# A change to a kernel

A Trainium2 kernel in raw Bass. Each change is traced through the code before it is run; then its result is given, and at the end why.

## The inputs

From the reference program:

~~~python
D_MODEL = 1024
BATCH = 1
SEQ = 512
DEPTH = 2
D_FF = 2816
LN_EPS = 1e-5
RMS_EPS = 1e-6
DEEPNORM_ALPHA = (2 * DEPTH) ** 0.25
DEEPNORM_BETA = (8 * DEPTH) ** -0.25
HALF_STEP = 0.5
N_EVEN = (DEPTH + 1) // 2
N_ODD = DEPTH // 2
NEG = -1e30
BIG = 1e9
ALIBI_MAX_BIAS = 8.0
MLA_HEADS = 8
MLA_Q_RANK = 384
MLA_KV_RANK = 256
MLA_NOPE = 64
MLA_ROPE = 32
MLA_V = 64
ROPE_THETA = 10000.0
MLA_BLOCK = 128
NSA_HEADS = 8
NSA_KV_GROUPS = 2
NSA_HEADS_PER_GROUP = NSA_HEADS // NSA_KV_GROUPS
NSA_HEAD_DIM = 64
CMP_LEN = 32
CMP_STRIDE = 16
CMP_HIDDEN = 256
SEL_BLOCK = 64
SEL_TOPK = 16
WIN = 512
NSA_CHUNK = SEL_BLOCK
DIL_PATTERNS = ((128, 1), (512, 4), (2048, 16))
DIL_GROUPS = 3
DIL_HEADS_PER_GROUP = 4
DIL_HEAD_DIM = 128
DIL_CHUNK = 128
DIL_MAX_WIN = 2048
NSA_KV_WIDTH = NSA_KV_GROUPS * NSA_HEAD_DIM
EVEN_SPLITS = (MLA_Q_RANK, MLA_KV_RANK, MLA_ROPE, NSA_HEADS * NSA_HEAD_DIM) + (NSA_KV_WIDTH,) * 6 + (3 * NSA_HEADS,)
EVEN_IN = sum(EVEN_SPLITS)
~~~

The reference program's inputs, by name, type and shape:

~~~text
x: float32 [1, 512, 1024]
positions: int32 [1, 512]
ln1_g: float32 [2, 1024]
ln1_b: float32 [2, 1024]
ffn1_w_gate: float32 [2, 1024, 2816]
ffn1_w_up: float32 [2, 1024, 2816]
ffn1_w_down: float32 [2, 2816, 1024]
mix_in_even: float32 [1, 1024, 1976]
mla_q_norm: float32 [1, 384]
mla_kv_norm: float32 [1, 256]
mla_w_uq: float32 [1, 384, 768]
mla_w_uk: float32 [1, 256, 512]
mla_w_uv: float32 [1, 256, 512]
nsa_cmp_pos: float32 [1, 32, 64]
nsa_cmp_k_w1: float32 [1, 2048, 256]
nsa_cmp_k_w2: float32 [1, 256, 64]
nsa_cmp_v_w1: float32 [1, 2048, 256]
nsa_cmp_v_w2: float32 [1, 256, 64]
mix_out_even: float32 [1, 1024, 1024]
mix_in_odd: float32 [1, 1024, 4608]
mix_out_odd: float32 [1, 512, 1024]
ln2_g: float32 [2, 1024]
ln2_b: float32 [2, 1024]
ffn2_w_gate: float32 [2, 1024, 2816]
ffn2_w_up: float32 [2, 1024, 2816]
ffn2_w_down: float32 [2, 2816, 1024]
ln3_g: float32 [2, 1024]
ln3_b: float32 [2, 1024]
~~~

## The kernel

This version passes the check below. Parts that the changes do not touch are left out, as marked.

~~~python
from contextlib import ExitStack
import numpy as np
import concourse.bass as bass
from concourse import mybir
F32 = mybir.dt.float32
F32R = mybir.dt.float32r
I32 = mybir.dt.int32
ACT = mybir.ActivationFunctionType
ALU = mybir.AluOpType
AX = mybir.AxisListType
P = 128
D_MODEL, SEQ, DEPTH, D_FF = 1024, 512, 2, 2816
KD = D_MODEL // P
KF = D_FF // P
TT = SEQ // P
ALPHA = (2 * DEPTH) ** 0.25
LN_EPS, RMS_EPS = 1e-5, 1e-6
BIG = 1e30
H = 8
Q_RANK, KV_RANK, NOPE, ROPE = 384, 256, 64, 32
KQ, KV = Q_RANK // P, KV_RANK // P
MLA_SCALE = (NOPE + ROPE) ** -0.5
DH = 64
NSA_SCALE = DH ** -0.5
NC = SEQ // 16 - 1
# ... lines 26 to 28 left out
DG, DHEADS = 3, 4
# ... lines 30 to 32 left out
C_INVD, C_RMS_EPS, C_FREQ, C_TURN, C_PHASE = range(5)
# ... lines 34 to 36 left out
PI2_C = float(2 * np.pi - PI2_A - PI2_B)
PI_SAFE = float(np.nextafter(np.float32(np.pi), np.float32(0)))
class Store:
    pass
RAW, SPLIT = 4, 2
UNIT = KD * P
LEAD = SPLIT
# ... lines 44 to 50 stand in the diff
VG = 2 * 2 * DH + 24
# ... lines 52 to 58 stand in the diff
U_EVEN = len(FFN_W)
U_ODD = 3 * len(FFN_W) + EVEN_UNITS
N_UNITS = len(WIDTH)
LN_OF_FFN = (0, 2, 3, 5)
GU_STEPS = KF // 2
DN_STEPS = 2
DN_UNITS = 12
def load_unit(sp, t, u, src, width, d=0):
    sp.wait_ge(t.units_split, d + (u + 1))
    sp.dma_start(t.raw[:, u % RAW, :width], src).then_inc(t.raw_landed[u % RAW], 16)
def split_hi(act, t, u, d=0):
    if u >= N_UNITS:
        return
    act.wait_ge(t.raw_landed[u % RAW], d * (16 // RAW) + 16 * (u // RAW + 1))
    act.wait_ge(t.units_used, d + (u + 1))
    act.activation(t.whi[:, u % SPLIT, :WIDTH[u]], t.raw[:, u % RAW, :WIDTH[u]],
                   ACT.Copy).then_inc(t.units_hi, 1)
def split_lo(dve, t, u, d=0):
    if u >= N_UNITS:
        return
    dve.wait_ge(t.units_hi, d + (u + 1))
    dve.tensor_tensor(t.wlo[:, u % SPLIT, :WIDTH[u]], t.raw[:, u % RAW, :WIDTH[u]],
                      t.whi[:, u % SPLIT, :WIDTH[u]].bitcast(F32), ALU.subtract
                      ).then_inc(t.units_split, 1)
def split_ready(pe, t, u, d=0):
    pe.wait_ge(t.units_split, d + (RAW + u + 1))
def used(eng, t, u, d=0):
    eng.wait_ge(t.units_used, d + (SPLIT + u + 1))
def product3(pe, out, wh, wl, xh, xl, start, stop):
    pe.matmul(out, wl, xh, start=start, stop=False)
    pe.matmul(out, wh, xl, start=False, stop=False)
    return pe.matmul(out, wh, xh, start=False, stop=stop)
def ffn_sync(sp, t, f):
# ... lines 92 to 97 left out
    with sp.Fori(0, DN_STEPS) as i:
        for j in range(DN_UNITS):
            m, part = divmod(j, 3)
            row = t.w_down[f][bass.ds(4 * i + m, 1)].rearrange("a p n -> p (a n)")
            at, w = DN_STARTS[part] * P, DN_BLOCKS[part] * P
            load_unit(sp, t, u0 + 2 * KF + j, row[:, at:at + w], w, DN_UNITS * i)
def first_pair(pe, t, u0, banks, x_ready):
    split_ready(pe, t, u0 + 1)
    for k in range(KD):
        pe.wait_ge(x_ready, k + 1)
        b = slice(k * P, k * P + P)
        for j in range(2):
# ... lines 110 to 112 left out
            if k == KD - 1:
                last.then_inc(t.units_used, 1)
def ffn_tensor(pe, t, f, x_ready):
    u0, ln = U_FFN[f], LN_OF_FFN[f]
    pe.sem_inc(t.h_mul[f], 2)
    pe.sem_inc(t.z_done[ln], 2)
    def gate_up(j, i):
# ... lines 120 to 127 left out
        last.then_inc(t.units_used, 1)
# ... lines 129 to 135 left out
    with pe.Fori(0, DN_STEPS) as i:
        for j in range(DN_UNITS):
            m, part = divmod(j, 3)
            split_ready(pe, t, u1 + j, DN_UNITS * i)
            if part == 0:
                pe.wait_ge(t.z_done[ln], 4 * i + (m + 1))
# ... lines 142 to 149 left out
            last.then_inc(t.units_used, 1)
# ... lines 151 to 226 left out
def norm_tensor(pe, t, ln):
# ... lines 228 to 237 left out
    pe.wait_ge(t.z_done[ln], KD + 2)
# ... lines 239 to 241 left out
    for n, (b, src) in enumerate(((7, t.zsum), (6, t.sq))):
        pe.wait_ge(t.diag, TT * 2 * ln + TT * (n + 1))
        pe.matmul(t.bank[b][:, :], t.ones[:, :], src[:, :], start=True, stop=True).then_inc(t.maps, 1)
def norm_scalar(act, t, ln):
# ... lines 246 to 248 left out
    act.wait_ge(t.z_done[ln], KD + 2)
    act.activation(t.sq[:, :], t.xt[:, KD - 1, :], ACT.Square).then_inc(t.last_sq, 1)
# ... lines 251 to 253 left out
    for k in range(KD) if ln < 5 else ():
        act.wait_ge(t.norm_b, KD * ln + k + 1)
        act.activation(t.xh[:, k, :], t.norm_tmp[k % 2][:, :], ACT.Identity,
                       bias=t.gains[:, 2 * which + 1, layer, k:k + 1],
                       scale=t.gains[:, 2 * which, layer, k:k + 1]).then_inc(t.x_hi[ln], 1)
def norm_vector(dve, t, ln):
# ... lines 260 to 265 left out
    dve.tensor_tensor(t.stats[:, :], t.part_stats[:, :], t.bank[7][:, 0:8], ALU.add).then_inc(c, 1)
    dve.wait_ge(c, 6 * ln + 2)
    dve.tensor_tensor(t.mu2[:, :], t.stats[:, 0:4], t.stats[:, 0:4], ALU.mult).then_inc(c, 1)
# ... lines 269 to 272 left out
    dve.reciprocal(t.rstd[:, :], t.std[:, :]).then_inc(c, 1)
    dve.wait_ge(c, 6 * ln + 5)
    for i in range(TT):
        dve.tensor_scalar(t.zsum[:, i * P:i * P + P], t.ident[:, :], t.rstd[:, i:i + 1], None,
                          ALU.mult).then_inc(t.diag, 1)
    dve.scalar_tensor_tensor(t.nmr[:, :], t.stats[:, 0:4], -1.0, t.rstd[:, :], ALU.mult,
                             ALU.mult).then_inc(c, 1)
    dve.wait_ge(c, 6 * ln + 6)
    for i in range(TT):
        dve.tensor_scalar(t.sq[:, i * P:i * P + P], t.ident[:, :], t.nmr[:, i:i + 1], None,
                          ALU.mult).then_inc(t.diag, 1)
    which, layer = ln % 3, ln // 3
    for k in range(KD + 2):
        if k < KD:
            dve.wait_ge(t.maps, 2 * ln + 1)
            dve.tensor_tensor(t.xt[:, k, :], t.xt[:, k, :], t.bank[7][:, :], ALU.mult).then_inc(t.norm_a, 1)
        if 1 <= k <= KD:
# ... lines 290 to 296 left out
            dve.tensor_tensor(t.norm_tmp[n % 2][:, :], t.xt[:, n, :], t.bank[6][:, :],
                              ALU.add).then_inc(t.norm_b, 1)
        if k >= 2:
            n = k - 2
            dve.wait_ge(t.norm_b, KD * ln + n + 1)
            dve.tensor_scalar(t.xt[:, n, :], t.norm_tmp[n % 2][:, :], t.gains[:, 2 * which, layer, n:n + 1],
                              t.gains[:, 2 * which + 1, layer, n:n + 1], ALU.mult,
                              ALU.add).then_inc(t.norm_c, 1)
# ... lines 305 to 310 left out
def out_proj_tile(pe, t, ln, m, wh, wl, oh, ol, tiles, o_ready):
    pe.wait_ge(t.z_done[ln], m + 1)
    pe.wait_ge(o_ready[0], o_ready[1])
    for k in range(tiles):
        b = slice(k * P, k * P + P)
        last = product3(pe, t.bank[4 + m % 2][:, :], wh[:, b], wl[:, b], oh[:, k, :], ol[:, k, :],
                        k == 0, k == tiles - 1)
    return last
def mixer_residual(dve, t, ln, m):
    dve.scalar_tensor_tensor(t.xt[:, m, :], t.xt[:, m, :], ALPHA, t.bank[4 + m % 2][:, :],
                             ALU.mult, ALU.add).then_inc(t.z_done[ln], 1)
T_BANKS = 2
PT_SLOTS = 4
def plan_items(raw_items):
    fill = chunk = 0
    items = []
    for n, it in enumerate(raw_items):
        runs, col = [], 0
        for q, k, d, coef, width in it["runs"]:
            at = 0
            while at < width:
                w = min(width - at, 512 - col % 512)
                runs.append((fill + col // 512, col % 512, col, w, q, k[:, at:at + w], d[:, at:at + w], coef))
                at, col = at + w, col + w
        fills = range(fill, fill + -(-col // 512))
        fill = fills[-1] + 1
        chunks, c0 = [], 0
        for b in range(0, len(it["blocks"]), 4):
            part = it["blocks"][b:b + 4]
            cols, here = c0, []
            for w, v in part:
                here.append((cols, w, v))
                cols += w
            chunks.append((chunk, b, here))
            chunk, c0 = chunk + 1, cols
        item = Store()
# ... lines 347 to 352 stand in the diff
    for f in it.fills:
        if f >= len(a.score):
            pe.wait_ge(a.scores_read, f - len(a.score) + 1)
        runs = [r for r in it.runs if r[0] == f]
        for _, bc, _, w, q, k, _, _ in runs:
            last = pe.matmul(a.score[f % len(a.score)][:, bc:bc + w], q, k, start=True, stop=True)
        last.then_inc(a.scores_ready, 1)
def turn_tensor(pe, a, it, c):
    chunk, _, blocks = it.chunks[c]
    pe.wait_ge(a.probs_ready, it.n + 1)
    if chunk >= T_BANKS:
        pe.wait_ge(a.pt_ready, chunk - T_BANKS + 1)
    for j, (col, w, _) in enumerate(blocks):
        last = pe.transpose(a.turn[chunk % T_BANKS][0:w, j * P:j * P + P],
                            a.s[:, it.n % a.slots, col:col + w], a.ident[:, :])
    last.then_inc(a.turned, 1)
def values_tensor(pe, a, it, c):
# ... lines 370 to 376 stand in the diff
                         a.pt[0:w, chunk % PT_SLOTS, j * P:j * P + P],
                         start=it.first and b0 + j == 0, stop=it.last and b0 + j == it.n_blocks - 1)
    last.then_inc(a.values_done, 1)
def attention_tensor(pe, a, items):
    for it in items[:a.lead]:
        scores_tensor(pe, a, it)
    behind = []
    for it in items:
        if it.n + a.lead < len(items):
            scores_tensor(pe, a, items[it.n + a.lead])
        for c in range(len(it.chunks)):
            turn_tensor(pe, a, it, c)
            behind.append((it, c))
            if len(behind) > 2:
# ... lines 391 to 470 stand in the diff
        s = a.s[:, it.n % a.slots, 0:it.width]
        g.wait_ge(a.inv_ready, 2 * (it.n + 1))
        g.tensor_scalar(s, s, a.inv[:, c], 1.0, ALU.mult, ALU.mult).then_inc(a.probs_ready, 1)
KPE, XCMP, KSW, QN, VSW, HCMP, UK, KC, VC, UV, UQ = 5, 6, 10, 12, 16, 20, 24, 28, 29, 30, 34
RMS_AFTER = 8
def emptied(n):
    return n + 1 if n < HCMP else n + 1 - (UK - HCMP)
def even_sync(sp, t):
    e = t.even
    for u in range(EVEN_UNITS):
        if u < VSW:
            src = t.ev_in[u]
        elif u < 19:
            src = t.ev_vg[:, VG_TILES[u - VSW][0] * VG:VG_TILES[u - VSW][1] * VG]
        elif u < 27:
            src = t.ev_w1[u - 19]
        elif u < 29:
            src = (t.ev_uk, t.ev_uv)[u - 27]
        elif u < 33:
            src = t.ev_uq[u - 29]
        else:
            src = t.ev_out[u - 33]
# ... lines 493 to 498 left out
def even_tensor(pe, t, x_ready):
    e = t.even
    def tile(n):
        if HCMP <= n - 4 < UK:
            pe.wait_ge(e.gelu, n - 3 - HCMP)
        elif n >= 4:
            pe.wait_ge(e.evac, emptied(n - 4))
        return t.bank[n % 4]
    def unit(u):
        split_ready(pe, t, U_EVEN + u)
        s = (U_EVEN + u) % SPLIT
        return t.whi[:, s, :], t.wlo[:, s, :]
    first_pair(pe, t, U_EVEN, t.bank[0:2], x_ready)
    for u in range(2, EVEN_IN_UNITS):
# ... lines 513 to 527 left out
        last.then_inc(t.units_used, 1)
# ... lines 529 to 534 left out
    for kind in range(2):
        for m in range(2):
            bank = tile(HCMP + 2 * kind + m)
            for half in range(2):
# ... lines 539 to 545 left out
                last.then_inc(t.units_used, 1)
    wh, wl = unit(27)
    for m in range(4):
        bank = tile(UK + m)
# ... lines 550 to 554 left out
        last.then_inc(e.tile_done if m < 3 else t.units_used, 1)
    bank = tile(KC)
    pe.wait_ge(e.gelu, 4)
    for m in range(2):
        last = pe.matmul(bank[:, 0:NB], t.w2k[:, m, :], e.gel[:, 0, m, :], start=m == 0, stop=m == 1)
    last.then_inc(e.tile_done, 1)
    bank = tile(VC)
# ... lines 562 to 565 left out
    last.then_inc(e.tile_done, 1)
    wh, wl = unit(28)
    for i in range(TT):
        bank = tile(UV + i)
# ... lines 570 to 573 left out
        last.then_inc(e.tile_done if i < TT - 1 else t.units_used, 1)
    for v in range(UQ_UNITS):
        wh, wl = unit(29 + v)
        for hh in range(2):
# ... lines 578 to 583 left out
            last.then_inc(t.units_used if hh else e.tile_done, 1)
    pe.wait_ge(e.evac, emptied(UQ + H - 1))
    pe.wait_ge(e.k_rot, H)
    attention_tensor(pe, e, e.items)
    pe.sem_inc(t.z_done[1], 2)
    for m in range(KD):
        wh, wl = unit(33 + m)
        out_proj_tile(pe, t, 1, m, wh, wl, t.xh, t.xl, KD, (e.o_ready, KD)).then_inc(t.units_used, 1)
def even_vector(dve, t):
    e = t.even
    def rope(bank, tab, out):
        dve.tensor_tensor(e.ra[64:96, :], bank[64:96, :], tab[64:96, :], ALU.mult).then_inc(e.rope, 1)
        dve.tensor_tensor(e.rb[64:96, :], bank[96:128, :], tab[96:128, :], ALU.mult).then_inc(e.rope, 1)
# ... lines 597 to 599 left out
    def empty(n, last):
        last.then_inc(e.evac, 1)
    for u in range(EVEN_UNITS - KD):
        split_lo(dve, t, U_EVEN + u + LEAD)
        if u < EVEN_IN_UNITS:
# ... lines 605 to 618 left out
            if u < VSW:
                last.then_inc(e.evac, 1)
            for i in range(TT) if u == EVEN_IN_UNITS - 1 else ():
                dve.tensor_copy(e.vn[:, :, i, :], t.bank[i][:, 0:2 * P].rearrange("p (a n) -> p a n", a=2))
                dve.tensor_copy(e.gate[:, i * 24:i * 24 + 24], t.bank[i][:, 2 * P:VG]).then_inc(e.evac, 1)
            if u in (RMS_AFTER + 1, RMS_AFTER + 2):
                r = u - RMS_AFTER - 1
                dve.wait_ge(e.rms_std, r + 1)
                dve.reciprocal(e.rs[:, r, :], e.rs[:, r, :]).then_inc(e.rms_inv, 1)
            if u == RMS_AFTER + 4:
                dve.wait_ge(e.rms_inv, 2)
                for x in range(KV + KQ):
                    dve.scalar_tensor_tensor(e.craw[:, x, :], e.craw[:, x, :], t.rms_g[:, x:x + 1],
                                             e.rs[:, 0 if x < KV else 1, :], ALU.mult,
                                             ALU.mult).then_inc(e.c_full, 1)
# ... lines 634 to 643 left out
        elif u == 27:
            dve.wait_ge(e.gate_exp, 1)
            dve.tensor_scalar(e.gate[:, :], e.gate[:, :], 1.0, None, ALU.add).then_inc(e.gate_step, 1)
            dve.wait_ge(e.gate_step, 1)
            dve.reciprocal(e.gate[:, :], e.gate[:, :]).then_inc(e.gate_step, 1)
            dve.wait_ge(e.gate_step, 2)
            dve.tensor_scalar(e.gate[:, 0:H], e.gate[:, 0:H], t.cmp_valid[:, 0:1], None,
                              ALU.mult).then_inc(e.gate_step, 1)
            for m in range(4):
                if m < 3:
                    dve.wait_ge(e.tile_done, m + 1)
# ... lines 655 to 657 left out
                dve.tensor_copy(e.kt[0:64, 2 * m + 1, :], t.bank[(UK + m) % 4][64:128, :]).then_inc(e.evac, 1)
            dve.wait_ge(e.tile_done, 4)
            dve.tensor_copy(e.kc[:, :], t.bank[KC % 4][:, 0:NB]).then_inc(e.evac, 1)
            dve.wait_ge(e.tile_done, 5)
            dve.tensor_copy(e.vc[0:NC, :], t.bank[VC % 4][0:NC, 0:2 * DH]).then_inc(e.evac, 1)
        elif u == 28:
            for i in range(TT):
                if i < TT - 1:
                    dve.wait_ge(e.tile_done, 6 + i)
                else:
                    used(dve, t, U_EVEN + u)
                dve.tensor_copy(e.vm[:, i, :], t.bank[(UV + i) % 4][:, :]).then_inc(e.evac, 1)
        elif u >= 29:
            for h in (2 * (u - 29), 2 * (u - 29) + 1):
                bank = t.bank[(UQ + h) % 4]
                if h % 2:
                    used(dve, t, U_EVEN + u)
                else:
                    dve.wait_ge(e.tile_done, 9 + h // 2)
                dve.tensor_scalar(e.qt[0:64, h, :], bank[0:64, :], MLA_SCALE, None, ALU.mult)
                dve.wait_ge(e.evac, emptied(UQ + h - 1))
                rope(bank, t.rope_q, e.qt[64:96, h, :]).then_inc(e.evac, 1)
# ... lines 680 to 686 stand in the diff
        mixer_residual(dve, t, 1, m)
def even_scalar(act, t):
    e = t.even
    for u in range(EVEN_UNITS - KD):
        split_hi(act, t, U_EVEN + u + LEAD)
        if 1 <= u <= KV + KQ:
            x = u - 1
            act.wait_ge(e.evac, x + 1)
# ... lines 695 to 697 left out
        if u == RMS_AFTER:
            for r in range(2):
                act.wait_ge(e.rms_sum, (KV, KV + KQ)[r])
                act.activation(e.rs[:, r, :], t.bank[4 + r][:, :], ACT.Sqrt,
                               bias=t.cst[:, C_RMS_EPS:C_RMS_EPS + 1]).then_inc(e.rms_std, 1)
        if u == RMS_AFTER + 5:
            for x in range(KV + KQ):
                act.wait_ge(e.c_full, x + 1)
                act.activation(e.ch[:, x, :], e.craw[:, x, :], ACT.Copy).then_inc(e.c_hi, 1)
        if u == 16:
            for kind in range(2):
                act.wait_ge(e.b_full, kind + 1)
                act.activation(e.bh[:, kind, :, :], e.bf[:, kind, :, :], ACT.Copy).then_inc(e.b_hi, 1)
        if u in (20, 22, 24, 26):
            m = (u - 20) // 2
            used(act, t, U_EVEN + u)
            act.activation(e.gel[:, m // 2, m % 2, :], t.bank[(HCMP + m) % 4][:, 0:NB],
                           ACT.Gelu_apprx_tanh).then_inc(e.gelu, 1)
# ... lines 716 to 722 stand in the diff
    for i in range(TT):
        w = width(i)
        if t.n_dist:
            g.wait_ge(t.dist_step, t.n_dist)
        t.n_dist += 1
        g.tensor_scalar(t.dist[:, 0:w], keys(i), t.neg_pos_q[:, i:i + 1], -1.0, ALU.add,
                        ALU.mult).then_inc(t.dist_step, 1)
        g.wait_ge(t.dist_step, t.n_dist)
        g.wait_ge(*mask_ready)
        t.n_dist += 1
        g.tensor_tensor(out[:, i, 0:w], out[:, i, 0:w], t.dist[:, 0:w], ALU.add
                        ).then_inc(t.dist_step, 1)
def even_gpsimd(g, t):
    e = t.even
    for kind in range(2):
        g.wait_ge(e.evac, XCMP + 2 * kind + 2)
        for m in range(CMP_K):
            src = e.x[:, kind, :, 2 * m:2 * m + 16 * (NC - 1) + 1:16]
# ... lines 741 to 746 left out
    g.wait_ge(t.units_used, SPLIT + U_EVEN + 27)
    g.wait_ge(t.dist_step, t.n_dist)
# ... lines 749 to 752 left out
def even_items(t):
    e = t.even
    raw = []
    for pair in range(H // 2):
        for i in range(TT):
            for h in (2 * pair, 2 * pair + 1):
# ... lines 759 to 761 left out
                place = (pair, DH * (h % 2), DH, i)
                end = pair if i == TT - 1 and h % 2 else None
                gate = lambda br: e.gate[:, i * 24 + br * H + h:i * 24 + br * H + h + 1]
                slope = -NSA_SLOPES[h]
                raw.append(dict(runs=[(q, e.kc[r, grp * NC:grp * NC + NC], e.distc[:, i, :], slope, NC)],
                                blocks=[(NC, e.vc[0:NC, grp * DH:grp * DH + DH])], gate=gate(0),
                                place=place, first=True, last=False, fill_end=None))
                for br in range(2):
                    raw.append(dict(runs=[(q, e.kn[r, br, 0:L], e.dist[:, i, 0:L], slope, L)],
                                    blocks=[(P, e.vn[:, br, j, grp * DH:grp * DH + DH]) for j in range(i + 1)],
                                    gate=gate(1 + br), place=place, first=False, last=br == 1,
                                    fill_end=end if br else None))
    for pair in range(H // 2):
        for i in range(TT):
            for h in (2 * pair, 2 * pair + 1):
                L = (i + 1) * P
                raw.append(dict(runs=[(e.qt[0:96, h, i * P:i * P + P], e.kt[0:96, h, 0:L], e.mask[:, SEQ - L:SEQ], -1.0, L)],
                                blocks=[(P, e.vm[:, j, h * DH:h * DH + DH]) for j in range(i + 1)],
                                place=(4 + pair, DH * (h % 2), DH, i), first=True, last=True,
                                fill_end=4 + pair if i == TT - 1 and h % 2 else None))
# ... lines 782 to 794 stand in the diff
            used(sp, t, U_ODD)
            for n in range(DG):
                sp.dma_start(t.odd.dist[n][:, :, :], t.dil_mask[n]).then_inc(t.masks_in[1], 16)
# ... lines 798 to 806 stand in the diff
        n, part = divmod(u, 4)
        split_ready(pe, t, U_ODD + u)
        s = (U_ODD + u) % SPLIT
        if n == 2 and part == 0:
            pe.wait_ge(o.evac, TT)
        for kk in range(2):
# ... lines 813 to 819 left out
        last.then_inc(t.units_used, 1)
    def unit(u):
        split_ready(pe, t, U_ODD + V_UNITS + u)
        s = (U_ODD + V_UNITS + u) % SPLIT
        bank = t.bank[ODD_BANKS[u % 2]]
        pe.wait_ge(o.evac, DG * TT + max(u - 1, 0))
        for k in range(KD):
            b = slice(k * P, k * P + P)
# ... lines 828 to 863 stand in the diff
        split_lo(dve, t, U_ODD + u + LEAD)
        if u % 4 == 3:
            used(dve, t, U_ODD + u)
# ... lines 867 to 907 stand in the diff
def odd_gpsimd(g, t):
    o = t.odd
    for n in range(DG):
        distances_gpsimd(g, t, o.dist[n], (t.masks_in[1], 48), lambda i: odd_keys(n, i)[1],
                         lambda i: t.pos_k[:, odd_keys(n, i)[0]:(i + 1) * P])
    attention_gpsimd(g, o, o.items)
def odd_items(t):
# ... lines 915 to 921 stand in the diff
                runs.append((o.q[:, side, n, i * P:i * P + P], o.k[:, side, n, first:first + w], o.dist[n][:, i, 0:w],
                             -DIL_SLOPES[n * DHEADS + hp], w))
# ... lines 924 to 930 stand in the diff
    dve.wait_ge(t.consts_in, t.n_consts)
    def step(n, ins):
        ins.then_inc(c, 1)
        dve.wait_ge(c, n)
    step(1, dve.tensor_scalar(t.neg_pos_q[:, :], t.pos_qi[:, :], -1.0, None, ALU.mult))
    step(2, dve.tensor_copy(t.pos_k[:, :], t.pos_ki[:, :]))
    step(3, dve.tensor_scalar(ang[:, :], t.pos_k[:, :], t.cst[:, C_FREQ:C_FREQ + 1], None, ALU.mult))
# ... lines 938 to 950 left out
def input_hi(act, t):
    for k in range(KD):
        act.wait_ge(t.x_in[k], 16)
        act.activation(t.xh[:, k, :], t.xt[:, k, :], ACT.Copy).then_inc(t.in_hi, 1)
def input_lo(g, t):
    for k in range(KD):
        g.wait_ge(t.in_hi, k + 1)
        g.tensor_tensor(t.xl[:, k, :], t.xt[:, k, :], t.xh[:, k, :].bitcast(F32),
                        ALU.subtract).then_inc(t.in_ready, 1)
def trunk(nc, d, out):
    t = Store()
    t.n_dist = 0
    t.x_t, t.w_gate, t.w_up, t.w_down = d["x_t"], d["w_gate"], d["w_up"], d["w_down"]
# ... lines 964 to 970 stand in the diff
        def sb(name, shape, dtype=F32, scope=ctx):
            return scope.enter_context(nc.sbuf_tensor(name, shape, dtype))
        def sem(name):
            return ctx.enter_context(nc.semaphore(name))
        def sems(name, n):
            return [sem(f"{name}_{i}") for i in range(n)]
        t.xt = sb("xt", [P, KD, SEQ])
# ... lines 978 to 980 left out
        t.whi = sb("whi", [P, SPLIT, UNIT], F32R)
        t.wlo = sb("wlo", [P, SPLIT, UNIT], F32R)
# ... lines 983 to 992 left out
        t.ident = sb("ident", [P, P])
# ... lines 994 to 1019 left out
        e.n_rope, e.ident = 0, t.ident
        e.lead, e.slots, e.copy_lag, e.out_lag = 5, 7, 3, 6
        with ExitStack() as scope:
# ... lines 1023 to 1044 left out
            with ExitStack() as part:
                e.craw = sb("e_craw", [P, KV + KQ, SEQ], F32, part)
                e.ch = sb("e_ch", [P, KV + KQ, SEQ], F32R, part)
                e.cl = sb("e_cl", [P, KV + KQ, SEQ], F32R, part)
                e.rs = sb("e_rs", [P, 2, SEQ], F32, part)
            e.s = sb("e_s", [P, e.slots, SEQ], F32, scope)
            e.pt = sb("e_pt", [P, PT_SLOTS, 4 * P], F32, scope)
# ... lines 1052 to 1058 stand in the diff
            o.v = sb("o_v", [P, TT, DG, DHEADS * P], F32, scope)
            o.dist = [sb(f"o_dist{n}", [P, TT, 2 * P if n == 0 else SEQ], F32, scope) for n in range(DG)]
            o.s = sb("o_s", [P, o.slots, 10 * P], F32, scope)
            o.pt = sb("o_pt", [P, PT_SLOTS, 4 * P], F32, scope)
            o.oh = sb("o_oh", [P, DHEADS, SEQ], F32R, scope)
            o.ol = sb("o_ol", [P, DHEADS, SEQ], F32R, scope)
            o.nmax, o.den, o.inv = (sb(n, [P, o.slots], F32, scope) for n in ("o_nmax", "o_den", "o_inv"))
        o.ktile = [0, 1, 2, 3]
        t.bank = [ctx.enter_context(nc.psum_tensor(f"bank{i}", [P, 512], F32)) for i in range(8)]
        e.score, e.turn, e.obank = t.bank[0:4], t.bank[4:6], t.bank[6:8]
        o.score, o.obank, o.turn = t.bank[0:3], t.bank[5:6], t.bank[6:8]
        t.consts_in, t.out_stored = sem("consts_in"), sem("out_stored")
        t.setup, t.sin_done, t.in_hi, t.in_ready = (sem(n) for n in ("setup", "sin_done", "in_hi", "in_ready"))
        t.units_hi, t.units_split, t.units_used = (sem(n) for n in ("units_hi", "units_split", "units_used"))
        t.dist_step = sem("dist_step")
        t.x_in, t.raw_landed, t.masks_in = sems("x_in", KD), sems("raw_landed", RAW), sems("masks_in", 2)
        t.h_mul, t.h_hi, t.h_ready, t.silu_done = (sems(n, 4) for n in ("h_mul", "h_hi", "h_ready", "silu_done"))
        t.z_done, t.acc = (sems(n, 6) for n in ("z_done", "acc"))
        t.x_hi, t.x_ready = (sems(n, 6) for n in ("x_hi", "x_ready"))
        t.col_sums, t.col, t.std_done, t.last_sq, t.diag, t.maps = (sem(n) for n in (
            "col_sums", "col", "std_done", "last_sq", "diag", "maps"))
        t.norm_a, t.norm_b, t.norm_c = (sem(n) for n in ("norm_a", "norm_b", "norm_c"))
        for a, name in ((e, "e"), (o, "o")):
            a.scores_ready, a.scores_read = sem(name + "_scores_ready"), sem(name + "_scores_read")
            a.max_ready, a.exp_done, a.inv_ready, a.probs_ready = (sem(f"{name}_{n}") for n in (
                "max_ready", "exp_done", "inv_ready", "probs_ready"))
            a.turned, a.pt_ready, a.values_done = (sem(f"{name}_{n}") for n in ("turned", "pt_ready", "values_done"))
            a.o_hi, a.o_ready, a.evac = (sem(f"{name}_{n}") for n in ("o_hi", "o_ready", "evac"))
        e.tile_done, e.squared, e.rms_sum, e.rms_std, e.rms_inv = (sem("e_" + n) for n in (
            "tile_done", "squared", "rms_sum", "rms_std", "rms_inv"))
        e.c_full, e.c_hi, e.c_lo, e.b_full, e.b_hi, e.b_lo = (sem("e_" + n) for n in (
# ... lines 1090 to 1096 stand in the diff
        def _(sp):
            ffn_sync(sp, t, 0)
            even_sync(sp, t)
            ffn_sync(sp, t, 1)
            ffn_sync(sp, t, 2)
            odd_sync(sp, t)
            ffn_sync(sp, t, 3)
            for k in range(KD):
                sp.wait_ge(t.norm_c, KD * 5 + k + 1)
                sp.dma_start(out[k], t.xt[:, k, :]).then_inc(t.out_stored, 16)
            sp.wait_ge(t.out_stored, 16 * KD)
        @block.tensor
        def _(pe):
            pe.sem_inc(t.units_used, SPLIT)
# ... lines 1111 to 1123 left out
        def _(act):
            for k in range(KD):
                act.dma_start(t.xt[:, k, :], t.x_t[k]).then_inc(t.x_in[k], 16)
# ... lines 1127 to 1143 left out
        def _(dve):
# ... lines 1145 to 1161 left out
        def _(g):
            for dst, src in small:
                g.dma_start(dst, src).then_inc(t.consts_in, 16)
# ... lines 1165 to 1179 left out
def constants():
# ... lines 1181 to 1187 left out
    for i in range(TT):
        first, w = odd_keys(0, i)
        win[:, i, :w] = full[:, i, first:first + w]
    half = ROPE // 2
# ... lines 1192 to 1196 left out
    turn = np.zeros(P)
# ... lines 1198 to 1211 left out
def blocks(w):
    k, m = w.shape
    return np.ascontiguousarray(w.reshape(k // P, P, m // P, P).transpose(2, 1, 0, 3)).reshape(m // P, P, -1)
def rows(w):
    k, m = w.shape
    return np.ascontiguousarray(w.reshape(k // P, P, m).transpose(1, 0, 2)).reshape(P, -1)
def layouts(inp):
# ... lines 1219 to 1231 left out
    cut = np.split(w, np.cumsum([Q_RANK, KV_RANK, ROPE, H * DH] + [2 * DH] * 6), axis=1)
    c_q, c_kv, k_pe, q, k_c, v_c, k_s, v_s, k_w, v_w, gate = cut
    half = ROPE // 2
# ... lines 1235 to 1252 left out
    uq = np.concatenate([uq, uq[..., NOPE + half:], uq[..., NOPE:NOPE + half]], axis=2)
    a["ev_uq"] = np.ascontiguousarray(blocks(uq.reshape(Q_RANK, H * P)).reshape(UQ_UNITS, 2, P, -1)
                                      .transpose(0, 2, 1, 3)).reshape(UQ_UNITS, P, -1)
    a["c_rms_g"] = np.ascontiguousarray(np.concatenate([inp["mla_kv_norm"][0], inp["mla_q_norm"][0]])
                                        .reshape(KV + KQ, P).T)
    a["ev_out"] = blocks(inp["mix_out_even"][0])
    od = inp["mix_in_odd"][0].reshape(D_MODEL, 3, DG, DHEADS, P)
# ... lines 1260 to 1267 stand in the diff
         for n, a in arrays.items()}
    for n in ("w_gate", "w_up", "w_down"):
        d[n] = [d[f"{n}{f}"] for f in range(4)]
    d["dil_mask"] = [d[f"dil_mask{n}"] for n in range(DG)]
    out = nc.dram_tensor("out_t", (KD, P, SEQ), F32, kind="ExternalOutput").ap()
    trunk(nc, d, out)
def kernel(**inputs):
# ... lines 1275 to 1282 left out
~~~

## The check

Each version is built for the chip and then run in the instruction-level simulator with its race detector on. The run must end, and the outputs must be finite and agree with the reference within bounds. A version can fail by a data race, a semaphore race, a deadlock, NaN or inf, wrong values, a read of memory that it has not written, or a refusal by the build. The simulator fills memory that was never written with NaN and refuses most reads of bytes that still belong to an earlier tile.

## Change 1, to the kernel above

~~~diff
--- before.py
+++ after.py
@@ -44,7 +44,8 @@
 EVEN_IN_UNITS, EVEN_CMP_UNITS, UQ_UNITS = 19, 8, 4
 EVEN_UNITS = EVEN_IN_UNITS + EVEN_CMP_UNITS + 2 + UQ_UNITS + KD
 ODD_IN_UNITS = 3 * DG * DHEADS
-ODD_UNITS = ODD_IN_UNITS + KD // 2
+ODD_OUT_UNITS = KD // 2 + 1
+ODD_UNITS = ODD_IN_UNITS + ODD_OUT_UNITS
 DN_BLOCKS = (8, 7, 7)
 DN_STARTS = (0, 8, 15)
 FFN_W = [KD * P] * (2 * KF) + [b * P for b in DN_BLOCKS] * KD
@@ -52,7 +53,7 @@
 VG_TILES = ((0, 3), (3, 6), (6, 8))
 EVEN_W = ([KD * P] * 16 + [(b - a) * VG for a, b in VG_TILES] + [KD * P] * EVEN_CMP_UNITS + [KV * 512] * 2
           + [2 * KQ * P] * UQ_UNITS + [KD * P] * KD)
-ODD_W = [KD * P] * ODD_UNITS
+ODD_W = [KD * P] * ODD_IN_UNITS + [2 * (DHEADS - 1) * P] * (KD // 2) + [KD * P]
 WIDTH = FFN_W + EVEN_W + FFN_W + FFN_W + ODD_W + FFN_W
 U_FFN = [0, len(FFN_W) + EVEN_UNITS, 2 * len(FFN_W) + EVEN_UNITS,
          3 * len(FFN_W) + EVEN_UNITS + ODD_UNITS]
@@ -347,6 +348,7 @@
         item.n, item.runs, item.fills, item.width, item.chunks = n, runs, fills, col, chunks
         item.n_blocks, item.gate, item.place = len(it["blocks"]), it.get("gate"), it["place"]
         item.first, item.last, item.fill_end = it["first"], it["last"], it["fill_end"]
+        item.opens = it.get("opens", it["first"] and it["place"][3] == 0)
         items.append(item)
     return items
 def scores_tensor(pe, a, it):
@@ -370,7 +372,7 @@
     chunk, b0, blocks = it.chunks[c]
     pe.wait_ge(a.pt_ready, chunk + 1)
     ofill, row, rows, slot = it.place
-    if it.first and c == 0 and slot == 0 and ofill >= len(a.obank):
+    if it.opens and c == 0 and ofill >= len(a.obank):
         pe.wait_ge(a.o_ready, ofill - len(a.obank) + 1)
     for j, (_, w, v) in enumerate(blocks):
         last = pe.matmul(a.obank[ofill % len(a.obank)][row:row + rows, slot * P:slot * P + P], v,
@@ -391,80 +393,74 @@
                 values_tensor(pe, a, *behind.pop(0))
     for it, c in behind:
         values_tensor(pe, a, it, c)
-def attention_vector(dve, a, items, lag, between):
-    def softmax_max(it):
-        if it.n >= a.slots:
-            dve.wait_ge(a.turned, items[it.n - a.slots].chunks[-1][0] + 1)
-        for f in it.fills:
-            dve.wait_ge(a.scores_ready, f + 1)
-            runs = [r for r in it.runs if r[0] == f]
-            for _, bc, sc, w, _, _, d, coef in runs:
-                last = dve.scalar_tensor_tensor(a.s[:, it.n % a.slots, sc:sc + w], d, coef,
-                                                a.score[f % len(a.score)][:, bc:bc + w], ALU.mult, ALU.add)
-            last.then_inc(a.scores_read, 1)
-        dve.wait_ge(a.scores_read, it.fills[-1] + 1)
-        dve.tensor_reduce(a.nmax[:, it.n % a.slots:it.n % a.slots + 1], a.s[:, it.n % a.slots, 0:it.width],
-                          AX.X, ALU.max, negate=True).then_inc(a.max_ready, 1)
-    def scale(it):
-        c = slice(it.n % a.slots, it.n % a.slots + 1)
-        dve.wait_ge(a.exp_done, it.n + 1)
-        one = dve.reciprocal(a.inv[:, c], a.den[:, c])
-        if it.gate is None:
-            one.then_inc(a.inv_ready, 2)
-        else:
-            one.then_inc(a.inv_ready, 1)
-            dve.wait_ge(a.inv_ready, 2 * it.n + 1)
-            dve.tensor_tensor(a.inv[:, c], a.inv[:, c], it.gate, ALU.mult).then_inc(a.inv_ready, 1)
-    def output_lo(it):
-        f = it.fill_end
+def softmax_max(dve, a, it):
+    if it.n >= a.slots:
+        dve.wait_ge(a.turned, a.items[it.n - a.slots].chunks[-1][0] + 1)
+    for f in it.fills:
+        dve.wait_ge(a.scores_ready, f + 1)
+        runs = [r for r in it.runs if r[0] == f]
+        for _, bc, sc, w, _, _, d, coef in runs:
+            last = dve.scalar_tensor_tensor(a.s[:, it.n % a.slots, sc:sc + w], d, coef,
+                                            a.score[f % len(a.score)][:, bc:bc + w], ALU.mult, ALU.add)
+        last.then_inc(a.scores_read, 1)
+    dve.wait_ge(a.scores_read, it.fills[-1] + 1)
+    dve.tensor_reduce(a.nmax[:, it.n % a.slots:it.n % a.slots + 1], a.s[:, it.n % a.slots, 0:it.width],
+                      AX.X, ALU.max, negate=True).then_inc(a.max_ready, 1)
+def softmax_scale(dve, a, it):
+    c = slice(it.n % a.slots, it.n % a.slots + 1)
+    dve.wait_ge(a.exp_done, it.n + 1)
+    one = dve.reciprocal(a.inv[:, c], a.den[:, c])
+    if it.gate is None:
+        one.then_inc(a.inv_ready, 2)
+    else:
+        one.then_inc(a.inv_ready, 1)
+        dve.wait_ge(a.inv_ready, 2 * it.n + 1)
+        dve.tensor_tensor(a.inv[:, c], a.inv[:, c], it.gate, ALU.mult).then_inc(a.inv_ready, 1)
+def output_lo(dve, a, it):
+    f = it.fill_end
+    if f is not None:
         dve.wait_ge(a.o_hi, f + 1)
         dve.tensor_tensor(a.ol[:, a.ktile[f], :], a.obank[f % len(a.obank)][:, :],
                           a.oh[:, a.ktile[f], :].bitcast(F32), ALU.subtract).then_inc(a.o_ready, 1)
+def attention_vector(dve, a, items):
     late = a.out_lag + 1
     for it in items:
-        softmax_max(it)
-        if it.n >= lag:
-            scale(items[it.n - lag])
-        between(it.n)
-        if it.n >= late and items[it.n - late].fill_end is not None:
-            output_lo(items[it.n - late])
-    if lag:
-        scale(items[-1])
+        softmax_max(dve, a, it)
+        if it.n >= 1:
+            softmax_scale(dve, a, items[it.n - 1])
+        if it.n >= late:
+            output_lo(dve, a, items[it.n - late])
+    softmax_scale(dve, a, items[-1])
     for it in items[len(items) - late:]:
-        if it.fill_end is not None:
-            output_lo(it)
-def attention_scalar(act, a, items, between):
-    def exponent(it):
-        c = slice(it.n % a.slots, it.n % a.slots + 1)
-        act.wait_ge(a.max_ready, it.n + 1)
-        if it.n >= a.slots:
-            act.wait_ge(a.inv_ready, 2 * (it.n - a.slots + 1))
-        s = a.s[:, it.n % a.slots, 0:it.width]
-        act.activation(s, s, ACT.Exp, bias=a.nmax[:, c], accum_out=a.den[:, c]).then_inc(a.exp_done, 1)
-    def copy_out(it):
-        for chunk, _, blocks in it.chunks:
-            w, cols = blocks[0][1], len(blocks) * P
-            act.wait_ge(a.turned, chunk + 1)
-            if chunk >= PT_SLOTS:
-                act.wait_ge(a.values_done, chunk - PT_SLOTS + 1)
-            act.activation(a.pt[0:w, chunk % PT_SLOTS, 0:cols], a.turn[chunk % T_BANKS][0:w, 0:cols],
-                           ACT.Copy).then_inc(a.pt_ready, 1)
-    def output_hi(it):
-        f = it.fill_end
+        output_lo(dve, a, it)
+def exponent(act, a, it):
+    c = slice(it.n % a.slots, it.n % a.slots + 1)
+    act.wait_ge(a.max_ready, it.n + 1)
+    if it.n >= a.slots:
+        act.wait_ge(a.inv_ready, 2 * (it.n - a.slots + 1))
+    s = a.s[:, it.n % a.slots, 0:it.width]
+    act.activation(s, s, ACT.Exp, bias=a.nmax[:, c], accum_out=a.den[:, c]).then_inc(a.exp_done, 1)
+def copy_out(act, a, it):
+    for chunk, _, blocks in it.chunks:
+        w, cols = blocks[0][1], len(blocks) * P
+        act.wait_ge(a.turned, chunk + 1)
+        if chunk >= PT_SLOTS:
+            act.wait_ge(a.values_done, chunk - PT_SLOTS + 1)
+        act.activation(a.pt[0:w, chunk % PT_SLOTS, 0:cols], a.turn[chunk % T_BANKS][0:w, 0:cols],
+                       ACT.Copy).then_inc(a.pt_ready, 1)
+def output_hi(act, a, it):
+    f = it.fill_end
+    if f is not None:
         act.wait_ge(a.values_done, it.chunks[-1][0] + 1)
         act.activation(a.oh[:, a.ktile[f], :], a.obank[f % len(a.obank)][:, :], ACT.Copy).then_inc(a.o_hi, 1)
-    for it in items:
-        exponent(it)
-        between(it.n)
-        if it.n >= a.copy_lag:
-            copy_out(items[it.n - a.copy_lag])
-        if it.n >= a.out_lag and items[it.n - a.out_lag].fill_end is not None:
-            output_hi(items[it.n - a.out_lag])
-    for n in range(len(items), len(items) + a.out_lag):
-        if n - a.copy_lag < len(items):
-            copy_out(items[n - a.copy_lag])
-        if items[n - a.out_lag].fill_end is not None:
-            output_hi(items[n - a.out_lag])
+def attention_scalar(act, a, items):
+    for n in range(len(items) + a.out_lag):
+        if n < len(items):
+            exponent(act, a, items[n])
+        if 0 <= n - a.copy_lag < len(items):
+            copy_out(act, a, items[n - a.copy_lag])
+        if n >= a.out_lag:
+            output_hi(act, a, items[n - a.out_lag])
 def attention_gpsimd(g, a, items):
     for it in items:
         c = slice(it.n % a.slots, it.n % a.slots + 1)
@@ -680,7 +676,7 @@
     dve.wait_ge(t.masks_in[0], 48)
     dve.wait_ge(t.dist_step, 4 * TT)
     dve.wait_ge(e.gate_step, 3)
-    attention_vector(dve, e, e.items, 1, lambda n: None)
+    attention_vector(dve, e, e.items)
     for m in range(KD):
         split_lo(dve, t, U_EVEN + EVEN_UNITS - KD + m + LEAD)
         used(dve, t, U_EVEN + EVEN_UNITS - KD + m)
@@ -716,7 +712,7 @@
         if u == 26:
             act.wait_ge(e.evac, HCMP)
             act.activation(e.gate[:, :], e.gate[:, :], ACT.Exp, scale=-1.0).then_inc(e.gate_exp, 1)
-    attention_scalar(act, e, e.items, lambda n: None)
+    attention_scalar(act, e, e.items)
     for m in range(KD):
         split_hi(act, t, U_EVEN + EVEN_UNITS - KD + m + LEAD)
 def distances_gpsimd(g, t, out, mask_ready, width, keys):
@@ -782,13 +778,14 @@
     return plan_items(raw)
 HEAD_UNITS = 2 * DG
 V_UNITS = 4 * DG
-AHEAD = (1, 1, 2, 2)
-def odd_units_after(n):
-    hp, i = divmod(n, TT)
-    if hp + 1 >= DHEADS:
-        return range(0)
-    first = HEAD_UNITS * (hp + 1) + sum(AHEAD[:i])
-    return range(first, first + AHEAD[i])
+BEFORE = 2
+BETWEEN = (2, 1, 1) + (1, 2, 2, 1) * (DHEADS - 2)
+def odd_units_between(n):
+    first = HEAD_UNITS + BEFORE + sum(BETWEEN[:n])
+    return range(first, first + (BETWEEN[n] if n < len(BETWEEN) else 0))
+def odd_pairs_between(n):
+    v = n - (DHEADS - 1) * TT
+    return range(v, v + 1) if v >= 0 else range(0)
 def odd_sync(sp, t):
     for u in range(ODD_UNITS):
         if u == 6:
@@ -798,9 +795,10 @@
         if u < V_UNITS:
             src = t.od_v[u]
         else:
-            src = t.od_qk[u - V_UNITS] if u < ODD_IN_UNITS else t.od_out[u - ODD_IN_UNITS]
+            src = t.od_qk[u - V_UNITS] if u < ODD_IN_UNITS else t.od_out[u - ODD_IN_UNITS] if u < ODD_UNITS - 1 else t.od_last
         load_unit(sp, t, U_ODD + u, src, ODD_W[u])
 ODD_BANKS = (3, 4)
+IN_EVACS = DG * TT + HEAD_UNITS * DHEADS
 def odd_tensor(pe, t, x_ready):
     o = t.odd
     for u in range(V_UNITS):
@@ -828,36 +826,52 @@
             last = product3(pe, bank[:, :], t.whi[:, s, b], t.wlo[:, s, b], t.xh[:, k, :],
                             t.xl[:, k, :], k == 0, k == KD - 1)
         last.then_inc(t.units_used, 1)
-    def between(n):
-        for u in odd_units_after(n):
-            unit(u)
-        if n % TT == TT - 1 and n + 1 < len(o.items):
-            pe.wait_ge(o.evac, DG * TT + HEAD_UNITS * (n // TT + 2))
+    def pair(v):
+        u = U_ODD + ODD_IN_UNITS + v
+        split_ready(pe, t, u)
+        pe.wait_ge(o.o_ready, DHEADS - 1)
+        for half in range(2):
+            m = 2 * v + half
+            pe.wait_ge(o.evac, IN_EVACS + m - 1)
+            for k in range(DHEADS - 1):
+                at = (half * (DHEADS - 1) + k) * P
+                b = slice(at, at + P)
+                last = product3(pe, t.bank[ODD_BANKS[m % 2]][:, :], t.whi[:, u % SPLIT, b],
+                                t.wlo[:, u % SPLIT, b], o.oh[:, k, :], o.ol[:, k, :], k == 0, k == DHEADS - 2)
+            last.then_inc(t.units_used if half else o.tile_done, 1)
     for u in range(HEAD_UNITS):
         unit(u)
     pe.wait_ge(o.evac, DG * TT + HEAD_UNITS)
-    odd_attention_tensor(pe, o, o.items, between)
+    scores_tensor(pe, o, o.items[0])
+    unit(HEAD_UNITS)
+    scores_tensor(pe, o, o.items[1])
+    unit(HEAD_UNITS + 1)
+    for it in o.items:
+        last = len(it.chunks) - 1
+        for c in range(last + 1):
+            turn_tensor(pe, o, it, c)
+            if c:
+                values_tensor(pe, o, it, c - 1)
+        for u in odd_units_between(it.n):
+            unit(u)
+        values_tensor(pe, o, it, last)
+        if it.n + 2 < len(o.items):
+            if (it.n + 2) % TT == 0:
+                pe.wait_ge(o.evac, DG * TT + HEAD_UNITS * ((it.n + 2) // TT + 1))
+            scores_tensor(pe, o, o.items[it.n + 2])
+        for v in odd_pairs_between(it.n):
+            pair(v)
     pe.sem_inc(t.z_done[4], 2)
-    for v in range(KD // 2):
-        u = ODD_IN_UNITS + v
-        split_ready(pe, t, U_ODD + u)
-        s = (U_ODD + u) % SPLIT
-        for half in range(2):
-            b = slice(half * 4 * P, (half + 1) * 4 * P)
-            last = out_proj_tile(pe, t, 4, 2 * v + half, t.whi[:, s, b], t.wlo[:, s, b], o.oh, o.ol,
-                                 DHEADS, (o.o_ready, DHEADS))
-            last.then_inc(t.units_used if half else o.half_done, 1)
-def odd_attention_tensor(pe, a, items, between):
-    scores_tensor(pe, a, items[0])
-    for it in items:
-        between(it.n)
-        for c in range(len(it.chunks)):
-            turn_tensor(pe, a, it, c)
-            if c:
-                values_tensor(pe, a, it, c - 1)
-        if it.n + 1 < len(items):
-            scores_tensor(pe, a, items[it.n + 1])
-        values_tensor(pe, a, it, len(it.chunks) - 1)
+    u = U_ODD + ODD_UNITS - 1
+    split_ready(pe, t, u)
+    pe.wait_ge(o.evac, IN_EVACS + KD)
+    pe.wait_ge(o.o_ready, DHEADS)
+    for m in range(KD):
+        b = slice(m * P, m * P + P)
+        pe.wait_ge(t.z_done[4], m + 1)
+        product3(pe, t.bank[ODD_BANKS[m % 2]][:, :], t.whi[:, u % SPLIT, b], t.wlo[:, u % SPLIT, b],
+                 o.oh[:, DHEADS - 1, :], o.ol[:, DHEADS - 1, :], True, True
+                 ).then_inc(t.units_used if m == KD - 1 else o.tile_done, 1)
 def odd_vector(dve, t):
     o = t.odd
     for u in range(V_UNITS):
@@ -867,41 +881,72 @@
             for i in range(TT):
                 dve.tensor_copy(o.v[:, i, u // 4, :], t.bank[4 * (u // 4 % 2) + i][:, :]).then_inc(o.evac, 1)
     def unit(u):
-        split_lo(dve, t, U_ODD + V_UNITS + u + LEAD)
         hp, r = divmod(u, HEAD_UNITS)
         kind, grp = divmod(r, DG)
         bank, side = t.bank[ODD_BANKS[u % 2]], hp % 2
         if hp >= 2 and r == 0:
-            dve.wait_ge(o.values_done, o.items[TT * (hp - 1) - 1].chunks[-1][0] + 1)
+            dve.wait_ge(o.scores_ready, o.items[TT * (hp - 1) - 1].fills[-1] + 1)
         used(dve, t, U_ODD + V_UNITS + u)
         if kind == 0:
             last = dve.tensor_scalar(o.q[:, side, grp, :], bank[:, :], DIL_SCALE, None, ALU.mult)
         else:
             last = dve.tensor_copy(o.k[:, side, grp, :], bank[:, :])
         last.then_inc(o.evac, 1)
+        split_lo(dve, t, U_ODD + V_UNITS + u + LEAD)
+    def pair(v):
+        u = U_ODD + ODD_IN_UNITS + v
+        for half in range(2):
+            m = 2 * v + half
+            if half:
+                used(dve, t, u)
+            else:
+                dve.wait_ge(o.tile_done, v + 1)
+            dve.scalar_tensor_tensor(t.xt[:, m, :], t.xt[:, m, :], ALPHA, t.bank[ODD_BANKS[m % 2]][:, :],
+                                     ALU.mult, ALU.add).then_inc(o.evac, 1)
+        split_lo(dve, t, u + LEAD)
     for u in range(HEAD_UNITS):
         unit(u)
-    def between(n):
-        for u in odd_units_after(n):
+    dve.wait_ge(t.dist_step, (4 + 2 * DG) * TT)
+    softmax_max(dve, o, o.items[0])
+    softmax_scale(dve, o, o.items[0])
+    for u in range(HEAD_UNITS, HEAD_UNITS + BEFORE):
+        unit(u)
+    for it in o.items:
+        if it.n + 1 < len(o.items):
+            softmax_max(dve, o, o.items[it.n + 1])
+            softmax_scale(dve, o, o.items[it.n + 1])
+        for u in odd_units_between(it.n):
             unit(u)
-    dve.wait_ge(t.dist_step, (4 + 2 * DG) * TT)
-    attention_vector(dve, o, o.items, 0, between)
-    for v in range(KD // 2):
-        split_lo(dve, t, U_ODD + ODD_IN_UNITS + v + LEAD)
-        dve.wait_ge(o.half_done, v + 1)
-        mixer_residual(dve, t, 4, 2 * v)
-        used(dve, t, U_ODD + ODD_IN_UNITS + v)
-        mixer_residual(dve, t, 4, 2 * v + 1)
+        output_lo(dve, o, it)
+        for v in odd_pairs_between(it.n):
+            pair(v)
+    u = U_ODD + ODD_UNITS - 1
+    dve.wait_ge(o.evac, IN_EVACS + KD)
+    for m in range(KD):
+        if m == KD - 1:
+            used(dve, t, u)
+        else:
+            dve.wait_ge(o.tile_done, KD // 2 + m + 1)
+        dve.tensor_tensor(t.xt[:, m, :], t.xt[:, m, :], t.bank[ODD_BANKS[m % 2]][:, :],
+                          ALU.add).then_inc(t.z_done[4], 1)
+    split_lo(dve, t, u + LEAD)
 def odd_scalar(act, t):
     o = t.odd
     for u in range(V_UNITS + HEAD_UNITS):
         split_hi(act, t, U_ODD + u + LEAD)
-    def between(n):
-        for u in odd_units_after(n):
+    exponent(act, o, o.items[0])
+    for u in range(HEAD_UNITS, HEAD_UNITS + BEFORE):
+        split_hi(act, t, U_ODD + V_UNITS + u + LEAD)
+    for it in o.items:
+        copy_out(act, o, it)
+        if it.n + 1 < len(o.items):
+            exponent(act, o, o.items[it.n + 1])
+        for u in odd_units_between(it.n):
             split_hi(act, t, U_ODD + V_UNITS + u + LEAD)
-    attention_scalar(act, o, o.items, between)
-    for v in range(KD // 2):
-        split_hi(act, t, U_ODD + ODD_IN_UNITS + v + LEAD)
+        output_hi(act, o, it)
+        for v in odd_pairs_between(it.n):
+            split_hi(act, t, U_ODD + ODD_IN_UNITS + v + LEAD)
+    split_hi(act, t, U_ODD + ODD_UNITS - 1 + LEAD)
 def odd_keys(g, i):
     first = max(i * P - DIL[g][0], 0)
     return first, (i + 1) * P - first
@@ -915,7 +960,7 @@
     o = t.odd
     raw = []
     for hp in range(DHEADS):
-        for i in range(TT):
+        for i in reversed(range(TT)):
             runs, blocks, side = [], [], hp % 2
             for n in range(DG):
                 first, w = odd_keys(n, i)
@@ -924,7 +969,7 @@
                 blocks += [(P, o.v[:, j, n, hp * P:hp * P + P]) for j in range(first // P, i + 1)]
             raw.append(dict(runs=runs,
                             blocks=blocks, place=(hp, 0, P, i), first=True, last=True,
-                            fill_end=hp if i == TT - 1 else None))
+                            opens=i == TT - 1, fill_end=hp if i == 0 else None))
     return plan_items(raw)
 def start_vector(dve, t):
     c, ang, turns = t.setup, t.lnbuf[0], t.lnbuf[1]
@@ -964,7 +1009,7 @@
     t.ev_in, t.ev_vg, t.ev_w1, t.ev_uk, t.ev_uv = (d[n] for n in (
         "ev_in", "ev_vg", "ev_w1", "ev_uk", "ev_uv"))
     t.ev_uq, t.ev_out = d["ev_uq"], d["ev_out"]
-    t.od_v, t.od_qk, t.od_out = d["od_v"], d["od_qk"], d["od_out"]
+    t.od_v, t.od_qk, t.od_out, t.od_last = (d["od_" + n] for n in ("v", "qk", "out", "last"))
     t.tri_mask, t.causal_mask, t.cmp_mask, t.dil_mask = (d[n] for n in (
         "tri_mask", "causal_mask", "cmp_mask", "dil_mask"))
     with ExitStack() as ctx:
@@ -1052,7 +1097,7 @@
         e.oh, e.ol = t.xh, t.xl
         e.ktile = [4, 5, 6, 7, 0, 1, 2, 3]
         o = t.odd = Store()
-        o.ident, o.slots, o.copy_lag, o.out_lag = t.ident, 3, 0, 0
+        o.ident, o.slots = t.ident, 3
         with ExitStack() as scope:
             o.q = sb("o_q", [P, 2, DG, SEQ], F32, scope)
             o.k = sb("o_k", [P, 2, DG, SEQ], F32, scope)
@@ -1090,7 +1135,7 @@
             "c_full", "c_hi", "c_lo", "b_full", "b_hi", "b_lo"))
         e.gelu, e.gate_exp, e.gate_step, e.rope, e.k_rot = (sem("e_" + n) for n in (
             "gelu", "gate_exp", "gate_step", "rope", "k_rot"))
-        o.half_done = sem("o_half_done")
+        o.tile_done = sem("o_tile_done")
         e.items, o.items = even_items(t), odd_items(t)
         block = ctx.enter_context(nc.Block())
         @block.sync
@@ -1260,8 +1305,10 @@
     a["od_qk"] = blocks(od[:, :2].transpose(0, 3, 1, 2, 4).reshape(D_MODEL, -1))
     a["od_v"] = np.ascontiguousarray(od[:, 2].reshape(4, 2, P, DG, DHEADS * P).transpose(3, 0, 2, 1, 4)
                                      ).reshape(V_UNITS, P, 2 * DHEADS * P)
-    a["od_out"] = np.ascontiguousarray(blocks(inp["mix_out_odd"][0]).reshape(KD // 2, 2, P, -1)
+    rest = (DHEADS - 1) * P
+    a["od_out"] = np.ascontiguousarray(blocks(inp["mix_out_odd"][0][:rest]).reshape(KD // 2, 2, P, -1)
                                        .transpose(0, 2, 1, 3)).reshape(KD // 2, P, -1)
+    a["od_last"] = rows(inp["mix_out_odd"][0][rest:])
     return a
 def build(nc, arrays):
     d = {n: nc.dram_tensor(n, a.shape, mybir.dt.from_np(a.dtype), kind="ExternalInput").ap()
~~~

### Trace

1. Hunks in order.
- Constants: ODD_UNITS becomes 36+5 = 41; ODD_W is 36 widths of 1024, 4 of 768, 1 of 1024; U_FFN[3] moves by one.
- `item.opens` replaces the slot-0 test before the first write of an `obank`.
- Attention helpers become top-level functions on `a.items`; the even calls lose `lag` and `between`.
- BEFORE, BETWEEN, `odd_pairs_between`; `od_last` load; IN_EVACS = 12+24 = 36.
- Odd tensor, vector and scalar: scores two items ahead, `pair` for three heads' output, a last unit for head 3, banks 3 and 4.
- Odd items in reverse i, `opens` at i=3, `fill_end` at i=0.
- `half_done` becomes `tile_done`; od_out is cut to 384 rows, od_last holds the rest.

2. Unit accounting. `units_used` must rise once per unit in order: 12 V units, 24 `unit`, 4 pairs (half 1), one last (m=7) give 41. Splits: ACT's first loop of 18 covers odd indices 2..19, BEFORE gives 20 and 21, sum(BETWEEN)=4+12=16 gives 22..37, pairs give 38..41, the tail gives 42. Indices 41 and 42 are FFN 3's first two units, which is the LEAD of 2. DVE's `split_lo` calls cover the same list in the same order. U_FFN[3] goes from 285 to 286, so residues mod 4 and mod 2 change; `load_unit` and `split_hi` compute slots from `u`, and `d*(16 // RAW)` with d=12 gives 48, three landings per slot, for any residue. The slot arithmetic inside `first_pair` is left out; U_FFN[0]=0 and U_FFN[1]=109 already use both parities.

3. Shapes. `blocks` of (384,1024) is (8,128,384); paired it is (4,128,768), with block (half*3+k)*128, matching `at`. `rows` of (128,1024) is (128,1024); `b = m*P` picks output tile m. ODD_W gives 768 and 1024, so loads, hi, lo and matmuls stay within written columns. `od_last` is created from the `layouts` arrays and taken as `d["od_last"]`. Head 3 is row block 384..511, and `ktile[3]=3` agrees.

4. Bank reuse in 3 and 4. `unit(u)` waits evac ≥ 12+u-1, the evacuation of u-2. Pair m waits `IN_EVACS + m - 1`: m=0 waits 35 (unit 22, bank 3), m=1 waits 36 (unit 23, bank 4), m=7 waits 42 (m=5). The last unit waits evac 44, then z_done ≥ m+1 after an initial 2, so m=2 needs the first residual. Scores use banks 0-2, values 5, turns 6 and 7; all V evacuations precede them through evac 18. No two engines meet in a bank here.

5. Does head hp have all its units before its scores? After n=2: 8+4 = 12 units, and scores(4) wait evac 24 = 12+12. After n=6: 18, evac 30. After n=10: 24, evac 36. All three agree.

6. q/k side reuse. The wait now uses `scores_ready` rather than `values_done`: can DVE overwrite q while a matmul reads it? For hp=2 the wait names the last fill of item 3, head 0's last item; hp=3 names item 7. Only scores read q and k, and the increment sits on the fill's last matmul; the Trainium skill's TensorE page says matmuls start and complete in program order. Unit 12 is met at n=3, when scores(3) were issued in PE trip 1. Closed both as a race and as a hang.

7. Start of the odd loops. PE: scores0 (fills 0-2), unit 6, scores1 (fills 3,4, needing scores_read 1 and 2), unit 7. DVE: max0, scale0, units 6, 7. ACT: exponent0, hi of 8 and 9. PE's unit 6 needs split 6, made in DVE's unit 4; DVE's unit 6 then splits 8, whose hi waits for unit 6 to be used. `split_lo` after the evacuation in `unit` still serves u+2 before PE asks for it. No cycle.

8. Middle trip, n=3. PE: turns(3) need probs(3), from scale(3) in DVE trip 2; unit 12; values; scores(5), whose fill f needs scores_read up to item 4, from max(4) at the head of DVE trip 3. DVE: max(4) needs scores(4) from PE trip 2; scale(4) needs exponent(4), which follows copy_out(3) and thus PE's turns(3). Units follow turns on PE and follow scale on DVE. output_lo(3) waits o_hi, after values(3). PE's item 4 opens with o_ready ≥ 1, from DVE trip 3, which needs nothing of PE trip 4.

9. Last trips. n=12: PE values(12), scores(14), pair(0) with o_ready 3 from DVE trip 11. DVE pair(0) comes after scale(13), so PE's turns(13) are fed. ACT's hi of 38 waits unit 36 used, namely pair(0). PE pair(1) needs DVE pair(0) only. n=15: values(15), output_hi, output_lo(15), pair(3). The last unit's split 40 comes with pair(2), o_ready 4 with output_lo(15). tile_done is 4 after the pairs, then waits 5..11 for m=0..6 and `used` for m=7. The queues drain.

10. Attention slots, three. `softmax_max(n)` waits turned of item n-3 before writing s, and nmax's earlier reader was waited for through exp_done in `softmax_scale`. turned also covers GpSimd's read of inv. exponent waits inv_ready 2*(n-2), so den has been read; a None gate gives the increment of 2 in one. pt slots: copy_out waits values of chunk-4, always an earlier item, since an item has at most 3 chunks here (10 blocks by the width of `o.s`).

11. Reversed slots in bank 5. Item 0 writes columns 384..511 and item 3 columns 0..127. Each slot's group closes before the next opens; a later `start=True` clears bits, not data, by the PSUM page of the Trainium skill. The bank is read after item 3 via values_done, and item 4 waits o_ready because `opens` moved too. Even items keep the old test as the default.

12. Residual. Pair writes ALPHA*xt plus heads 0-2; the later add reads xt after `dve.wait_ge(o.evac, IN_EVACS + KD)`, so the same-engine read after write has its semaphore. Each DVE instruction has one PSUM input. z_done increments only on the final add, so the norm sees complete sums. oh[:,3] written by ACT is disjoint from the oh[:,0:3] that pairs read.

13. Even refactor. Scale lag 1, late = 7, and the ACT loop over len+out_lag issue the same order as before; `a.items` is set before the block. `norm_tensor`'s opening lines are left out, yet it starts with the same z_done counts and its printed banks are 6 and 7, whose last ACT reads precede o_ready 4.

14. Weighing. No fault was found in counts, banks, slots or order. The riskiest new access is DVE's overwrite of o.q and o.k two heads later, closed by `dve.wait_ge(o.scores_ready, o.items[TT * (hp - 1) - 1].fills[-1] + 1)`. Some doubt stays with the unprinted norm and FFN lines. The version should pass.

Verdict before the run: it passes the check (chance of passing: 90 in 100).

### Result

The version passed the check.

## Why change 1 passed

A near version deadlocked:

~~~text
DeadlockException: Deadlock detected!
simulate(): machine quiescent with 51 timeline(s) still parked — deadlock:
  core 0 I-11619: parked on SemWait { wait: SyncWait { sync_type: semaphore, id: 106, ant_name: Some("units_hi"), wait_mode: sem_ge_imm, wait_value: Some(288), wait_reg: None }, receive_overhead_ns: 7 }
  core 0 I-12875: parked on SemWait { wait: SyncWait { sync_type: semaphore, id: 144, ant_name: Some("z_done_4"), wait_mode: sem_ge_reg, wait_value: None, wait_reg: Some("Pool_tmp_12663") }, receive_overhead_ns: 8 }
[cut]
~~~

From that version to this one:

~~~diff
--- before.py
+++ after.py
@@ -923,5 +923,4 @@
     u = U_ODD + ODD_UNITS - 1
     dve.wait_ge(o.evac, IN_EVACS + KD)
-    split_lo(dve, t, u + LEAD)
     for m in range(KD):
         if m == KD - 1:
@@ -931,4 +930,5 @@
         dve.tensor_tensor(t.xt[:, m, :], t.xt[:, m, :], t.bank[ODD_BANKS[m % 2]][:, :],
                           ALU.add).then_inc(t.z_done[4], 1)
+    split_lo(dve, t, u + LEAD)
 def odd_scalar(act, t):
     o = t.odd
~~~

The place most easily broken is the end of `odd_vector`. There `split_lo(dve, t, u + LEAD)` stands after the eight final adds.

U_ODD is 3·68+41 = 245, so `u` is 285 and `u + LEAD` is 287. `split_lo` then waits units_hi ≥ 288. That count comes from ACT's `split_hi` of unit 287, which waits units_used ≥ 288. Two of those are the initial SPLIT, so units 0 to 285 must be used. Unit 285 counts as used only when PE's last product, m = 7, completes. PE's `pe.wait_ge(t.z_done[4], m + 1)` starts from 2, so m = 2 needs the first DVE add.

The near version put the split before the loop. DVE waited on units_hi, ACT on unit 285, and PE on the adds queued behind DVE's wait. The message shows this: a wait for units_hi 288 is parked, and so is one on z_done_4, likely the Pool queue's norm wait. PE's and ACT's own waits are not printed; they follow from the code.

With the adds first, m = 7 completes, ACT splits unit 287's high part, and the low split follows. The rule comes from the code: a wait on an in-order queue must not stand before the work that feeds it.

The trace in hindsight. The forecast was right. Steps 2 and 9 decided it, but only in part: step 2 places the tail split ("the tail gives 42") and step 4 notes that "m=2 needs the first residual". Step 9 then ends with "The queues drain" without joining the two, so the order of the tail `split_lo` and the adds was never tested; step 14 named q and k instead. The recounts hold: 41 units, evac 24, 30 and 36, tile_done 5 to 11, U_FFN[3] 286. Steps 2 and 13 rested on left-out FFN and norm lines; the pass settles that doubt for the simulator, not for the chip.

To carry over. When a prefetch split for the next layer is placed beside a loop that trades semaphores with PE, compute which unit must be used before that split can start, and check that the loop's work freeing it stands earlier on the same queue.
